# A change to a kernel

A Trainium2 kernel in raw Bass. Each change is traced through the code before it is run; then its result is given, and at the end why.

## The inputs

From the reference program:

~~~python
D_MODEL = 1024
BATCH = 1
SEQ = 256
DEPTH = 1
MLA_HEADS = 8
QK_NOPE_DIM = 64
QK_ROPE_DIM = 32
QK_HEAD_DIM = QK_NOPE_DIM + QK_ROPE_DIM
V_HEAD_DIM = 64
Q_LORA_RANK = 256
KV_LORA_RANK = 128
ROPE_THETA = 10000.0
Q_BLOCK = 128
MLA_OUT = MLA_HEADS * V_HEAD_DIM
MLA_IN = Q_LORA_RANK + KV_LORA_RANK + QK_ROPE_DIM
RWKV_HEADS = 8
RWKV_HEAD_DIM = 64
RWKV_DIM = RWKV_HEADS * RWKV_HEAD_DIM
DECAY_LORA = 64
ICLR_LORA = 64
VRES_LORA = 32
GATE_LORA = 128
RWKV_GN_EPS = 64e-5
RWKV_IN = 3 * RWKV_DIM + DECAY_LORA + ICLR_LORA + GATE_LORA
N_IN = MLA_IN + RWKV_IN
MIX_DIM = MLA_OUT + RWKV_DIM
N_EXPERTS = 32
TOP_K = 4
D_FF_EXPERT = D_MODEL
SWIGLU_LIMIT = 7.0
SWIGLU_ALPHA = 1.702
EXPERT_BLOCK = 128
DEEPNORM_ALPHA = (2 * DEPTH) ** 0.25
DEEPNORM_BETA = (8 * DEPTH) ** -0.25
LN_EPS = 1e-5
RMS_EPS = 1e-6
DEPTH_2 = 2
D_MIX = D_MODEL
HEAD_DIM = 64
FOX_WIDTH = D_MIX // 4
DIL_WIDTH = D_MIX // 4
HGRN_WIDTH = D_MIX // 2
FOX_HEADS = FOX_WIDTH // HEAD_DIM
HGRN_EXPAND = 128
def setup_inputs(seed=0):
    out = dict(first_inputs(seed))
    for name, value in second_inputs(seed + 1).items():
        if name != "x":
            out[name + "_2"] = value
    return out
def setup_inputs(seed=0):
    import zlib
    import numpy as np
    out = dict(_drawn_inputs(seed))
    spreads = {}
    factors = {'q_norm_g': 3.226,
     'kv_norm_g': 3.079,
     'mla_out_g': 2.913,
     'rwkv_w2': 4.918,
     'rwkv_a2': 3.145,
     'rwkv_k_k': 5.948,
     'rwkv_k_a': 5.257,
     'rwkv_gn_g': 4.098,
     'rwkv_gn_b': 4.517,
     'router_b': 3.451,
     'exp_b1': 7.83,
     'exp_b2': 5.177,
     'ffn1_norm_2': 4.718,
     'mix_norm_2': 4.033,
     'hgrn_lower_bounds_2': 32.443,
     'hgrn_out_norm_2': 24.764,
     'ffn2_norm_2': 5.658,
     'final_norm_2': 8.212}
    for name, (base, spread) in spreads.items():
        noise = np.random.default_rng([zlib.crc32(name.encode()), seed]).standard_normal(out[name].shape)
        drawn = base * np.exp(spread * noise) if base else spread * noise
        out[name] = jnp.asarray(drawn.astype(out[name].dtype))
    for name, factor in factors.items():
        out[name] = (out[name] * factor).astype(out[name].dtype)
    return out
~~~

## The kernel

This version passes the check below. Parts that the changes do not touch are left out, as marked.

~~~python
from contextlib import ExitStack
import numpy as np
import concourse.bass as bass
from concourse import mybir
ALU = mybir.AluOpType
ACT = mybir.ActivationFunctionType
F32 = mybir.dt.float32
F32R = mybir.dt.float32r
I32 = mybir.dt.int32
U8 = mybir.dt.uint8
AX_X = mybir.AxisListType.X
P = 128
T = 256
TT = T // P
D = 1024
DC = D // P
ALPHA = 2.0 ** 0.25
HEADS = 8
NOPE, ROPE, VDIM = 64, 32, 64
QK = NOPE + ROPE
QLORA, KVLORA = 256, 128
RW = 512
HP = RW // P
# ... lines 24 to 27 left out
E = 32
# ... lines 29 to 36 left out
RING = 12
RING2 = 4
SLOT = 2048
ADA_UNITS, IN_UNITS = 24, 8
# ... lines 41 to 44 left out
ADA_THIRD = ADA_UNITS // 3
ORDER = ([("ada0", n, n) for n in range(ADA_THIRD)] + [("in", n, (8 + n) % RING) for n in range(IN_UNITS)]
         + [("ada1", n, (n + 4) % 8) for n in range(ADA_THIRD)] + [("ada2", n, (n + 4) % 8) for n in range(ADA_THIRD)]
         + [("wo", n, slot) for n, slot in enumerate(WO_SLOTS)])
UNIT = {(kind, n): u for u, (kind, n, _) in enumerate(ORDER)}
SLOT_OF = [slot for _, _, slot in ORDER]
U_EXP = len(ORDER)
SCRATCH = 8
# ... lines 53 to 60 left out
PI_3 = float(np.float32(TWO_PI - PI_1 - PI_2))
ROUND = 1.5 * 2.0 ** 23
NEG = -1.0e30
ABSENT = -3.0e38
TAKEN = -3.3e38
H_ON_ACT = 5
X_ON_POOL = 5
def shape_constants():
    i = np.arange(P)
    f = np.float32
    base, rwkv = {}, {}
    base["ident"] = np.eye(P)
    base["ones"] = np.ones((P, P))
# ... lines 74 to 90 left out
        sel[h, h] = 1
        sel[32 + h, h] = 1
# ... lines 93 to 99 stand in the diff
    col[QK:, 0] = np.stack([-inv, inv], 1).reshape(-1)
    base["freq_mla"] = col
    inv = (np.float32(500000.0) ** (-np.arange(0, 16, 2, dtype=f) / f(16))).astype(f)
# ... lines 103 to 122 left out
    at, where = 0, {}
    for name, a in parts.items():
        where[name] = (at, a.shape[1])
# ... lines 126 to 128 left out
BASE_AT, BASE_N = columns(BASE_PARTS)
# ... lines 130 to 137 left out
    at, out = base, {}
# ... lines 139 to 146 left out
class Steps:
    def __init__(self, engine, sem, own):
        self.engine, self.sem, self.own, self.count = engine, sem, own, {}
    def tell(self, ins, name):
        self.count[name] = self.count.get(name, 0) + 1
        ins.then_inc(self.sem(name), 1)
    def step(self, ins, name=None):
        name = name or self.own
        self.tell(ins, name)
        self.engine.wait_ge(self.sem(name), self.count[name])
# ... lines 157 to 162 left out
        self.block = self.nc.Block()
        self.block.__enter__()
        return self
    def sem(self, name):
        return self.pool[self.names.setdefault(name, len(self.names))]
# ... lines 168 to 174 left out
def build(nc, A, out, stop=None):
    with ExitStack() as ctx:
        names = {}
        def sb(name, shape, dt=F32, where=ctx, align=32):
            names[name] = names.get(name, 0) + 1
            if names[name] > 1:
                name = f"{name}_{names[name]}"
            return where.enter_context(nc.sbuf_tensor(name, shape, dt, align_bytes=align))
        xT = sb("xT", [P, DC, T])
        hT = sb("hT", [P, DC, T])
        base = sb("base", [P, BASE_N])
# ... lines 186 to 188 left out
        ring = sb("ring", [P, RING, SLOT], where=to_experts, align=1024)
        bank = [ctx.enter_context(nc.psum_tensor(f"bank{i}", [P, 512], F32)) for i in range(8)]
# ... lines 191 to 196 left out
        used = ctx.enter_context(nc.semaphore("ring_units_used"))
# ... lines 198 to 202 left out
        ident, ones, heads64 = const("ident"), const("ones"), const("heads64")
        def par(name, c=0, n=1):
            return params[:, AT[name] + c:AT[name] + c + n]
        def slot3(k, c):
            return ring[:, k, :].rearrange("p (c n) -> p c n", c=c)
        def load_unit(sp, kind, n, src, c=None):
            u = UNIT[(kind, n)]
            if released_before(u):
                sp.wait_ge(used, released_before(u))
            slot = SLOT_OF[u]
            sp.dma_start(slot3(slot, c) if c else ring[:, slot, :], src).then_inc(loaded[slot], 16)
# ... lines 214 to 220 left out
        def sum_ada(pe, third, b, units=range(ADA_THIRD)):
            for n in units:
                unit_ready(pe, f"ada{third}", n)
                for j in range(4):
                    ins = nc.tensor.matmul(b[32 * j:32 * j + 32, :], c_wide[:, n, :], ring[:, unit_slot(f"ada{third}", n), 512 * j:512 * j + 512],
                                           start=(n == 0), stop=(n == ADA_THIRD - 1), skip_group_check=True)
                ins.then_inc(used, 1)
            return ins
# ... lines 229 to 235 left out
            return w[:, c0:c0 + n].rearrange("(c p) n -> p c n", p=P)
        block1 = ctx.enter_context(ExitStack())
# ... lines 238 to 243 stand in the diff
        mla = block1.enter_context(ExitStack())
        q_lat = sb("q_lat", [P, 2, T], where=mla)
# ... lines 246 to 248 left out
        tab = sb("tab", [P, 4, T], where=mla)
        w_uk = sb("w_uk", [P, HEADS * NOPE], where=mla)
        w_uv = sb("w_uv", [P, HEADS * VDIM], where=mla)
        own_rows, partner_rows, turn_rows = slice(NOPE, QK), slice(QK, P), slice(NOPE, P)
# ... lines 253 to 268 left out
        q_all, tmp = (ring[:, SCRATCH + 2 * j, :].rearrange("p (h t) -> p h t", t=T) for j in range(2))
        k_all = ring[0:QK, SCRATCH + 1, :].rearrange("p (h t) -> p h t", t=T)
        with ExitStack() as c1, Stage(nc, pool) as S:
# ... lines 272 to 289 left out
            roots = sb("latent_roots", [P, 2, T], where=c1)
# ... lines 291 to 379 left out
            def _(dve):
# ... lines 381 to 408 left out
                dst, bias = mod_third(0)
# ... lines 410 to 453 left out
            def _(pe):
                pe.wait_ge(sem("base_loaded"), 16)
                pe.wait_ge(sem("rows_loaded"), 16)
                nc.tensor.transpose(bank[1][:, 0:N_B], rows[0:N_B, 1, :], ident[0:N_B, 0:N_B]).then_inc(sem("params_turned"), 1)
                nc.tensor.transpose(bank[0][:, 0:N_A], rows[0:N_A, 0, :], ident[0:N_A, 0:N_A]).then_inc(sem("params_turned"), 1)
# ... lines 459 to 471 left out
                for n in range(N_TILES):
# ... lines 473 to 475 left out
                    if n == 6:
# ... lines 477 to 479 left out
                        nc.tensor.matmul(bank[6][:, T:2 * T], ones, squares[:, 2, :], start=True, stop=True).then_inc(sem("latent_sums"), 1)
                    for k, (w, h) in enumerate(parts_of([part[:, n % 3, :, :] for part in w_parts], h_parts)):
                        for c in range(DC):
# ... lines 483 to 485 left out
                            if k == 0 and c == 0 and n >= 4 and n % 2 == 0:
                                ins.then_inc(used, 1)
                    ins.then_inc(sem("tile_ready"), 1)
                pe.wait_ge(sem("tile_ready"), N_TILES)
                pe.sem_inc(used, 1)
        if stop == "inproj":
            return
# ... lines 493 to 499 stand in the diff
                    if h >= 2:
                        pe.wait_ge(sem("masked"), h - 1)
# ... lines 502 to 504 left out
                def turn(h):
                    pe.wait_ge(sem("probs_scaled"), h + 1)
                    if h >= 2:
                        pe.wait_ge(sem("turned_taken"), h - 1)
# ... lines 509 to 511 left out
                def values(h):
                    pe.wait_ge(sem("turned_taken"), h + 1)
                    if h >= 4 and h % 2 == 0:
                        pe.wait_ge(sem("out_taken"), h // 2 - 1)
                    o = bank[4 + h // 2 % 2][64 * (h % 2):64 * (h % 2) + 64, :]
                    nc.tensor.matmul(o[:, 0:T], v(h, 0), S.turned[:, h % 2, 0:T], start=True, stop=False, skip_group_check=True)
                    nc.tensor.matmul(o[:, P:T], v(h, 1), S.turned[:, h % 2, T:T + P], start=False, stop=True,
                                     skip_group_check=True).then_inc(sem("out_ready"), 1)
# ... lines 520 to 522 left out
                for h in range(n):
                    if h + 2 < n:
                        scores(h + 2)
# ... lines 526 to 531 stand in the diff
                def soften(h):
                    b = h % 2
# ... lines 534 to 536 left out
                    st.step(nc.vector.tensor_tensor(S.masked[:, b, :], bank[b][:, 0:3 * P], mask, ALU.add), "masked")
# ... lines 538 to 551 left out
                    st.tell(nc.vector.tensor_copy(dst(pair), bank[4 + pair % 2][:, 0:T]), "out_taken")
# ... lines 553 to 563 left out
            def scalar(act, st, S, after_two):
                sem = S.sem
                def exps(h):
# ... lines 567 to 570 left out
                    for a in range(TT):
                        at = slice(AT_KEYS[a], AT_KEYS[a] + KEYS[a])
                        st.tell(nc.scalar.activation(S.probs[:, b, at], S.masked[:, b, at], ACT.Exp, bias=S.shift[:, b, a:a + 1],
                                                     scale=scale, accum_out=S.den[:, b, a:a + 1]), "probs_ready")
# ... lines 575 to 586 left out
            S.masked = sb("masked", [P, 2, 3 * P], where=where)
            S.probs = sb("probs", [P, 2, 3 * P], where=where)
            S.turned = sb("turned", [P, 2, 3 * P], where=where)
            S.peak = sb("peak", [P, 2, TT], where=where)
            S.shift = sb("shift", [P, 2, TT], where=where)
            S.den = sb("den", [P, 2, TT], where=where)
# ... lines 593 to 600 stand in the diff
            PAIRS = HEADS // 2
            def heads_of(i):
                return slice(2 * i, 2 * i + 2)
# ... lines 604 to 606 left out
            def _(sp):
                sp.dma_start(lora[0:64, :], A["rwkv_w2"][0]).then_inc(recurrence_in, 16)
                sp.dma_start(lora[64:128, :], A["rwkv_a2"][0]).then_inc(recurrence_in, 16)
                sp.dma_start(g2[:, :], A["rwkv_g2"][0]).then_inc(recurrence_in, 16)
            @S.block.tensor
            def _(pe):
                def pair(i):
                    if i >= 2:
                        pe.wait_ge(sem("q_taken"), i - 1)
# ... lines 616 to 625 left out
                def other_pairs():
                    for i in range(2, PAIRS):
                        pair(i)
                    for a in range(TT):
                        nc.tensor.matmul(bank[2 + a][:, :], kv_lat[:, P * a:P * a + P], w_uv[:, :], start=True, stop=True).then_inc(sem("v_ready"), 1)
                def before_turns():
# ... lines 632 to 639 stand in the diff
                att_pe(pe, S,
# ... lines 641 to 656 stand in the diff
                def take(i):
                    act.wait_ge(sem("q_ready"), i + 1)
                    st.tell(nc.scalar.activation(q_all[:, heads_of(i), :], pairs_of(bank[6 + i % 2][:, :]), ACT.Copy), "q_taken")
                    act.wait_ge(sem("k_ready"), i + 1)
                    st.tell(nc.scalar.activation(k_all[0:NOPE, heads_of(i), :], pairs_of(bank[4 + i % 2][0:NOPE, :]), ACT.Copy), "k_taken")
# ... lines 662 to 681 stand in the diff
                def rotate(i):
                    dve.wait_ge(sem("q_taken"), i + 1)
                    own, partner, turned = (b[r, heads_of(i), :] for b, r in ((q_all, own_rows), (q_all, partner_rows), (tmp, own_rows)))
                    nc.vector.tensor_tensor(turned, partner, tab[partner_rows, 3:4, :].to_broadcast([ROPE, 2, T]), ALU.mult)
# ... lines 686 to 706 stand in the diff
        rwkv = block1.enter_context(ExitStack())
        rc = sb("rwkv_const", [P, RWKV_N], where=rwkv)
# ... lines 709 to 724 left out
        with ExitStack() as c4, Stage(nc, pool) as S:
            sem = S.sem
            sig, csum, iclr, e2, e0, e1, kk, sq = ring_scratch
# ... lines 728 to 730 left out
            def _(sp):
                sp.dma_start(rc[:, :], A["const_rwkv"]).then_inc(sem("const_loaded"), 16)
                sp.dma_start(wo_first[:, :, :], wo_rows(0)).then_inc(wo_first_loaded, 16)
                for n in range(ADA_THIRD):
                    load_ada(sp, 2, n)
            @S.block.tensor
            def _(pe):
# ... lines 738 to 741 left out
                for m in range(HP):
                    nc.tensor.matmul(bank[2 + m // 2][:, T * (m % 2):T * (m % 2) + T], lora[64:128, P * m:P * m + P], ps[64:128, 12, :],
                                     start=True, stop=True).then_inc(sem("iclr_ready"), 1)
                for m in range(HP):
# ... lines 746 to 752 stand in the diff
                    ins = nc.tensor.matmul(bank[4 + j][:, :], heads64, sq[:, 512 * j:512 * j + 512], start=True, stop=True)
                ins.then_inc(sem("bonus_ready"), 1)
# ... lines 755 to 757 left out
                for which, src, need in order:
# ... lines 759 to 769 left out
                    if which == 3:
                        pe.wait_ge(sem("mod_rows_ready"), 1)
# ... lines 772 to 777 stand in the diff
                for m in range(HP):
                    act.wait_ge(sem("decay_ready"), m // 2 * 2 + 2)
                    ins = nc.scalar.activation(sig[:, T * m:T * m + T], bank[m // 2][:, T * (m % 2):T * (m % 2) + T], ACT.Sigmoid,
                                               bias=par("rwkv_w0", m))
                st.tell(ins, "acts_done")
                for m in range(HP):
                    act.wait_ge(sem("iclr_ready"), m // 2 * 2 + 2)
                    ins = nc.scalar.activation(iclr[:, T * m:T * m + T], bank[2 + m // 2][:, T * (m % 2):T * (m % 2) + T], ACT.Sigmoid,
                                               bias=par("rwkv_a0", m))
                st.tell(ins, "acts_done")
                act.wait_ge(sem("gate_ready"), 1)
# ... lines 789 to 795 stand in the diff
                st.tell(nc.scalar.activation(e2, csum, ACT.Exp, scale=EXP_M05), "exps")
                st.tell(nc.scalar.activation(e0, e0, ACT.Exp, scale=-EXP_M05), "exps")
                for n in range(8):
                    which = (3, 0, 1, 2)[n // 2]
                    act.wait_ge(sem("nat_ready"), n + 1)
                    st.tell(nc.scalar.activation(nat[:, which, n % 2, :], bank[n % 4][:, :], ACT.Copy), "nat_taken")
# ... lines 802 to 810 stand in the diff
                st.step(nc.vector.tensor_tensor(e0, csum, sig, ALU.subtract), "csum_ready")
                dve.wait_ge(sem("acts_done"), 2)
# ... lines 813 to 830 left out
                dst, bias = mod_third(1)
# ... lines 832 to 836 left out
        with ExitStack() as c5, Stage(nc, pool) as S:
# ... lines 838 to 863 left out
            def _(sp):
                sp.wait_ge(sem("ta_ready"), 1)
                load_unit(sp, "wo", 0, wo_rows(1), 2)
                for n in range(8):
                    k = (n + 4) % 8
                    sp.wait_ge(used, UNIT[("ada2", n)] + 1)
                    sp.dma_start(ring[:, k, :], A["exp_w1"][0, 0, P * k:P * k + P, :]).then_inc(loaded[k], 16)
            @S.block.gpsimd
            def _(gps):
                gps.wait_ge(sem("low_ready"), 2)
                for n, b in enumerate(LEVELS):
                    for q in range(2):
                        if n:
                            gps.wait_ge(sem("x_ready"), 2 * (n - 1) + q + 1)
                        nc.gpsimd.tensor_tensor(low_b[:, 8 * q:8 * q + 8, :], low[:, 8 * q:8 * q + 8, :],
                                                rconst(f"lower{b}").unsqueeze(1).to_broadcast([P, 8, CH]), ALU.mult
                                                ).then_inc(sem("low_b_ready"), 1)
# ... lines 881 to 1081 left out
            def _(dve):
# ... lines 1083 to 1100 left out
                    st.step(nc.vector.tensor_tensor(inv_t[:, part, :], inv_t[:, part, :], eight("same"), ALU.add), "inv_ready")
# ... lines 1102 to 1104 left out
                    st.step(nc.vector.tensor_tensor(inv[:, part, :], inv[:, part, :], eight("same"), ALU.add), "inv_grown")
# ... lines 1106 to 1140 left out
                dst, bias = mod_third(2)
# ... lines 1142 to 1147 left out
        with ExitStack() as c6, Stage(nc, pool) as S:
            sem = S.sem
            o = hT[:, 4:8, :]
            sq = sb("sq", [P, HP, T], where=c6)
# ... lines 1152 to 1154 left out
            def _(sp):
                for n in (1, 2):
                    load_unit(sp, "wo", n, wo_rows(n + 1), 2)
# ... lines 1158 to 1179 left out
                    pe.wait_ge(sem("roots"), j + 1)
# ... lines 1181 to 1183 left out
            def _(act):
                for j in range(2):
                    act.wait_ge(sem("centered"), j + 1)
                    nc.scalar.activation(square_pairs[j], pairs[j], ACT.Square).then_inc(sem("squares"), 1)
                for j in range(2):
                    act.wait_ge(sem("vars"), j + 1)
                    nc.scalar.activation(square_pairs[j], bank[6 + j][:, :], ACT.Sqrt, bias=64e-5, scale=1.0 / 64).then_inc(sem("roots"), 1)
            @S.block.vector
            def _(dve):
                st = Steps(dve, sem, "dve_step")
                for j in range(2):
                    dve.wait_ge(sem("means"), j + 1)
                    st.tell(nc.vector.scalar_tensor_tensor(pairs[j], bank[4 + j][:, :], -1.0 / 64, pairs[j], ALU.mult, ALU.add), "centered")
                for j in range(2):
                    dve.wait_ge(sem("squares"), j + 1)
                    st.step(nc.vector.tensor_tensor(pairs[j], pairs[j], flat(gate[:, 2 * j:2 * j + 2, :]), ALU.mult))
                for j in range(2):
                    dve.wait_ge(sem("roots"), j + 1)
                    st.step(nc.vector.reciprocal(square_pairs[j], square_pairs[j]))
                    st.step(nc.vector.tensor_tensor(pairs[j], pairs[j], square_pairs[j], ALU.mult))
                    nc.vector.tensor_tensor(pairs[j], pairs[j], flat(bonus[:, 2 * j:2 * j + 2, :]), ALU.add)
# ... lines 1205 to 1208 left out
        def layer_norm(S, x, root, sq, banks, total=None):
            sem = S.sem
            mean, var = bank[banks[0]][:, 0:T], bank[banks[1]][:, 0:T]
            def tensor(pe):
                if total is not None:
                    pe.wait_ge(sem("x_added"), 1)
                    nc.tensor.matmul(mean, ones, total, start=True, stop=True).then_inc(sem("mean_ready"), 1)
# ... lines 1216 to 1225 left out
            def scalar(act):
                for j in range(4):
                    act.wait_ge(sem("centered"), j + 1)
                    nc.scalar.activation(sq[:, 2 * j:2 * j + 2, :], x[:, 2 * j:2 * j + 2, :], ACT.Square).then_inc(sem("squares"), 1)
                act.wait_ge(sem("var_ready"), 1)
                nc.scalar.activation(root, var, ACT.Sqrt, bias=1e-5, scale=1.0 / D).then_inc(sem("root_ready"), 1)
# ... lines 1232 to 1249 left out
        with ExitStack() as c7, Stage(nc, pool) as S:
            sem = S.sem
            sq = h_nat[:, :, :].rearrange("p a (c t) -> p (a c) t", t=T)
            root = sb("root", [P, T], where=c7)
# ... lines 1254 to 1257 left out
            x_gain = sb("x_gain", [P, 2, DC], where=c7)
# ... lines 1259 to 1261 left out
            work = sb("work", [P, TT, E], where=c7)
            chosen = sb("chosen", [P, TT, E], F32R, where=c7)
            chosen_f = chosen[:, :, :].bitcast(F32)
            top = sb("top", [P, TT, 8], where=c7)
            total_gate = sb("total_gate", [P, TT], where=c7)
            most = sb("most", [P, 4], where=c7)
            limits = sb("limits", [P, 3], where=c7)
            first_exp = sb("first_exp", [P, 1], where=c7)
            before_r = sb("before_r", [P, P], F32R, where=c7)
            ones_r = sb("ones_r", [P, P], F32R, where=c7)
            b = sb("b", [P, F_E + D // 2], where=c7)
            ln_pe, ln_act, ln_dve = layer_norm(S, xT, root[:, :], sq, (2, 3), total[:, :])
            @S.block.sync
            def _(sp):
                sp.wait_ge(sem("b_loaded"), 128)
                for k in range(8):
                    sp.dma_start(ring_odd[:, k, :], A["exp_w1"][0, 1, P * k:P * k + P, :]).then_inc(loaded_odd[k], 16)
                for n in (2, 3, 0, 1):
                    if 8 + n in WO_SLOTS:
                        sp.wait_ge(used, UNIT[("wo", WO_SLOTS.index(8 + n))] + 1)
                    sp.dma_start(slot3(8 + n, 2), A["exp_w2"][0, 0, T * n:T * n + T, :].rearrange("(x p) n -> p x n", p=P)
                                 ).then_inc(loaded[8 + n], 16)
            @S.block.tensor
            def _(pe):
# ... lines 1286 to 1294 left out
                pe.sem_inc(used, 2)
# ... lines 1296 to 1304 left out
                for c in range(DC):
                    if c < H_ON_ACT:
                        pe.wait_ge(sem("h_ready"), c + 1)
                    else:
                        pe.wait_ge(sem("h_ready_dve"), c - H_ON_ACT + 1)
# ... lines 1310 to 1322 left out
                nc.tensor.matmul(bank[5][:, E:2 * E], before_r[:, :], chosen[:, 1, :], start=True, stop=False)
                nc.tensor.matmul(bank[5][:, E:2 * E], ones_r[:, :], chosen[:, 0, :], start=False, stop=True)
                nc.tensor.matmul(bank[5][:, 2 * E:3 * E], ones_r[:, :], chosen[:, 0, :], start=True, stop=False)
                nc.tensor.matmul(bank[5][:, 2 * E:3 * E], ones_r[:, :], chosen[:, 1, :], start=False, stop=True).then_inc(sem("ranks_ready"), 1)
            @S.block.gpsimd
            def _(gps):
                gps.wait_ge(sem("x_gain_ready"), 1)
                for c in range(X_ON_POOL):
                    gps.wait_ge(sem("h_ready"), c + 1)
                    nc.gpsimd.tensor_scalar(xT[:, c, :], xT[:, c, :], x_gain[:, 0, c:c + 1], x_gain[:, 1, c:c + 1], ALU.mult, ALU.add)
            @S.block.scalar
            def _(act):
                act.dma_start(w_r[:, :, :], A["router_w"][0].rearrange("(c p) e -> p c e", p=P)).then_inc(sem("router_loaded"), 16)
                act.dma_start(b_r[:, :], A["router_b"].to_broadcast([P, E])).then_inc(sem("router_loaded"), 16)
# ... lines 1337 to 1341 left out
                for j in range(2):
                    nc.scalar.activation(xT[:, 4 * j:4 * j + 4, :], xT[:, 4 * j:4 * j + 4, :], ACT.Copy, scale=ALPHA).then_inc(sem("x_scaled"), 1)
                nc.scalar.activation(before_r[:, :], const("before"), ACT.Copy)
                nc.scalar.activation(ones_r[:, :], ones, ACT.Copy).then_inc(sem("rank_parts"), 1)
                act.wait_ge(sem("b_loaded"), 128)
                nc.scalar.activation(b_parts[:, :], b[:, :], ACT.Copy).then_inc(sem("b_rounded"), 1)
                ln_act(act)
                nc.scalar.activation(first_exp[:, :], ones[:, 0:1], ACT.Exp)
                act.wait_ge(sem("h_gain_ready"), 1)
                for c in range(H_ON_ACT):
                    act.wait_ge(sem("scaled"), c // 2 + 1)
                    nc.scalar.activation(hT[:, c, :], xT[:, c, :], ACT.Identity, bias=h_gain[:, 1, c:c + 1], scale=h_gain[:, 0, c:c + 1]).then_inc(sem("h_ready"), 1)
                act.wait_ge(sem("groups_ready"), 1)
                nc.scalar.activation(groups[:, :], bank[4][:, 0:T], ACT.Copy).then_inc(sem("groups_taken"), 1)
                for n in range(4):
                    if n == 3:
                        act.wait_ge(sem("shifted_logits"), 1)
                        nc.scalar.activation(work[:, :, :], work[:, :, :], ACT.Exp).then_inc(sem("exp_ready"), 1)
                    act.wait_ge(sem("h_turned"), n + 1)
                    nc.scalar.activation(h_nat[:, n // 2, 512 * (n % 2):512 * (n % 2) + 512], bank[n % 2][:, :], ACT.Copy).then_inc(sem("h_turned_taken"), 1)
                act.wait_ge(sem("x_gain_ready"), 1)
                for c in range(X_ON_POOL, DC):
                    act.wait_ge(sem("h_ready_dve"), c - H_ON_ACT + 1)
                    nc.scalar.activation(xT[:, c, :], xT[:, c, :], ACT.Identity, bias=x_gain[:, 1, c:c + 1], scale=x_gain[:, 0, c:c + 1])
            @S.block.vector
            def _(dve):
                st = Steps(dve, sem, "dve_step")
                nc.vector.tensor_tensor(h_gain[:, 0, :], par("ln1_g", 0, DC), mod[:, 32:40], ALU.mult)
                st.step(nc.vector.tensor_tensor(h_gain[:, 1, :], par("ln1_b", 0, DC), mod[:, 32:40], ALU.mult))
# ... lines 1371 to 1409 left out
                st.step(nc.vector.tensor_tensor(work[:, :, :], scores, wide(top[:, :, 0:1]), ALU.subtract), "shifted_logits")
# ... lines 1411 to 1418 left out
                dve.wait_ge(sem("exp_ready"), 1)
# ... lines 1420 to 1426 left out
        PAIRS = E // 2
        LAST = PAIRS - 1
        with ExitStack() as c8:
# ... lines 1430 to 1439 left out
            with nc.Fori(0, n_passes) as p, Stage(nc, pool) as S:
                sem = S.sem
                @S.block.sync
                def _(sp):
# ... lines 1444 to 1462 left out
                    for k in range(8):
                        sp.wait_ge(used, p * (8 * E) + (8 * E + (U_EXP - 16 + k + 1)))
                        src = A["exp_w2"][0, E - 2 + k // 4, T * (k % 4):T * (k % 4) + T, :]
                        sp.dma_start(slot3(k, 2), src.rearrange("(x p) n -> p x n", p=P)).then_inc(loaded[k], 16)
                    with sp.If(p < n_passes - 1):
                        for k in range(8):
                            sp.wait_ge(used_down, p * (4 * E) + (4 * (E - 2) + k + 1))
                            sp.dma_start(ring[:, k, :], A["exp_w1"][0, 0, P * k:P * k + P, :]).then_inc(loaded[k], 16)
# ... lines 1471 to 1473 left out
                def _(pe):
# ... lines 1475 to 1495 left out
                    def up(e, side, i):
                        if not isinstance(e, int) or e:
                            pe.wait_ge(sem("up_taken"), e)
                        pe.wait_ge(sem("chosen"), e + 1)
                        for b in range(2):
                            nc.tensor.matmul(bank[b][:, :], choose[:, side, :], b_parts[:, 512 * b:512 * b + 512],
                                             start=True, stop=False, skip_group_check=True)
                        for c in range(DC):
                            if side == 0 and c % 4 == 0:
                                pe.wait_ge(sem("xt_taken"), e + c // 4 + 1)
                            up_landed(c, side, i)
                            for q, at, b in ((0, 0, 0), (3, 64, 1), (1, 0, 1), (2, 64, 0)):
                                ins = nc.tensor.matmul(bank[b][at:at + SLOTS, :], xt[:, c, SLOTS * side:SLOTS * side + SLOTS],
                                                       (ring, ring_odd)[side][:, c, 512 * q:512 * q + 512], start=False, stop=(c == DC - 1), skip_group_check=True)
                            ins.then_inc(used, 1)
# ... lines 1511 to 1582 left out
                            nc.scalar.activation(xt[:, 4 * n:4 * n + 4, :].rearrange("p c s -> p (c s)"), bank[4 + n][:, :], ACT.Copy).then_inc(sem("xt_taken"), 1)
# ... lines 1584 to 1750 left out
        root = sb("root", [P, T])
# ... lines 1752 to 1761 left out
        masked = sb("masked", [P, 2, 3 * P])
        probs = sb("probs", [P, 2, 3 * P])
        turned = sb("turned", [P, 2, 3 * P])
# ... lines 1765 to 1774 left out
        tmp = silu[:, :, :].rearrange("p g (a t) -> p (g a) t", a=2)
# ... lines 1776 to 1827 left out
                nc.scalar.activation(root[:, :], total, ACT.Sqrt, bias=1e-6, scale=1.0 / D).then_inc(sem(f + "root"), 1)
            def turn_root(dve):
                dve.wait_ge(sem(f + "root"), 1)
# ... lines 1831 to 1845 left out
        def opening(S, f):
# ... lines 1847 to 1849 left out
            def tensor(pe):
                pe.wait_ge(sem("halves_added"), 2)
                for c in range(2):
                    ins = nc.tensor.matmul(mean, ones, halves[:, c, :], start=(c == 0), stop=(c == 1))
                ins.then_inc(sem("mean_ready"), 1)
                for c in range(4):
                    pe.wait_ge(sem("pairs_added"), c // 2 + 1)
                    ins = nc.tensor.matmul(var, ones, squares[:, 4 * (c // 2) + c % 2, :], start=(c == 0), stop=(c == 3))
                ins.then_inc(sem("var_ready"), 1)
            def scalar(act):
# ... lines 1860 to 1865 left out
                for c in range(DC):
                    act.wait_ge(sem("scaled"), c // 2 + 1)
                    nc.scalar.activation(h_parts[0][:, c, :], xT[:, c, :], ACT.Identity, bias=open_gain[:, 1, c:c + 1],
                                         scale=open_gain[:, 0, c:c + 1]).then_inc(sem(f + "h_high"), 1)
# ... lines 1870 to 1909 left out
        def ffn(S, f, L, base_unit, norm_name, first, flip, update, after, tables=None, opens=None):
# ... lines 1911 to 2072 left out
        def mixing(S, f, L, base_unit, flip, update):
# ... lines 2074 to 2086 left out
            def _(gps):
                gps.wait_ge(sem(f + "total"), 1)
                nc.gpsimd.memset(at_[:, :, :, :], 0.0).then_inc(sem(f + "cleared"), 1)
            @S.block.tensor
            def _(pe):
# ... lines 2092 to 2124 left out
                def partner(j):
# ... lines 2126 to 2134 left out
                        pe.wait_ge(sem(f + "rotated"), 2)
                    if h >= 2:
                        pe.wait_ge(sem(f + "masked"), h - 1)
# ... lines 2138 to 2148 left out
                        pe.wait_ge(sem(f + "turned_taken"), h)
# ... lines 2150 to 2152 left out
                def values(h):
                    pe.wait_ge(sem(f + "turned_taken"), h + 1)
# ... lines 2155 to 2163 left out
                    nc.tensor.matmul(o[:, P:T], v(1), turned[:, h % 2, T:T + P], start=False, stop=True,
                                     skip_group_check=True).then_inc(sem(f + "values"), 1)
# ... lines 2166 to 2257 left out
                pe.wait_ge(sem(f + "masked"), 7)
# ... lines 2259 to 2267 left out
                pe.wait_ge(sem(f + "masked"), 8)
# ... lines 2269 to 2393 left out
                def rotate(j):
                    q = qk[:, 4 + 2 * j:6 + 2 * j, :]
                    dve.wait_ge(sem(f + "partners"), j + 1)
                    st.step(nc.vector.tensor_tensor(tmp[:, 2 * j:2 * j + 2, :], pair(bk[2][:, :]), sin2, ALU.mult), f + "partner_taken")
                    st.step(nc.vector.tensor_tensor(q, q, cos2, ALU.mult))
                    st.tell(nc.vector.tensor_tensor(q, q, tmp[:, 2 * j:2 * j + 2, :], ALU.add), f + "rotated")
# ... lines 2400 to 2546 left out
                        ins = nc.vector.tensor_scalar(part_[:, :, :], const("ones")[:, 0:DC].unsqueeze(2).to_broadcast([P, DC, FOX_ROWS]), 0.0, None, ALU.mult)
# ... lines 2548 to 2589 left out
            def _(pe):
                for c in range(DC):
                    if c % 4 == 0:
                        pe.wait_ge(sem("squares"), c // 4 + 1)
                    ins = nc.tensor.matmul(bank[0][:, 0:T], ones, sq[:, c, :], start=(c == 0), stop=(c == DC - 1))
                ins.then_inc(sem("total_ready"), 1)
                for n in range(4):
                    for j in range(4):
                        c = 4 * (n // 2) + j
                        pe.wait_ge(sem("h_ready"), c + 1)
                        ins = nc.tensor.transpose(bank[1 + n][:, P * j:P * j + P], hT[:, c, P * (n % 2):P * (n % 2) + P], ident)
                    ins.then_inc(sem("y_turned"), 1)
            @S.block.scalar
            def _(act):
                for j in range(2):
                    nc.scalar.activation(sq[:, 4 * j:4 * j + 4, :], xT[:, 4 * j:4 * j + 4, :], ACT.Square).then_inc(sem("squares"), 1)
                act.wait_ge(sem("total_ready"), 1)
                nc.scalar.activation(root[:, :], bank[0][:, 0:T], ACT.Sqrt, bias=1e-6, scale=1.0 / D).then_inc(sem("root_ready"), 1)
                for n in range(4):
                    act.wait_ge(sem("y_turned"), n + 1)
                    nc.scalar.activation(y[:, n % 2, 512 * (n // 2):512 * (n // 2) + 512], bank[1 + n][:, :], ACT.Copy).then_inc(sem("y_ready"), 1)
            @S.block.vector
            def _(dve):
                st = Steps(dve, sem, "dve_step")
                dve.wait_ge(sem("root_ready"), 1)
                st.step(nc.vector.reciprocal(root[:, :], root[:, :]))
                for c in range(DC):
                    st.tell(nc.vector.scalar_tensor_tensor(hT[:, c, :], xT[:, c, :], par("final_norm_2", c), root[:, :], ALU.mult, ALU.mult), "h_ready")
            @S.block.sync
            def _(sp):
                for n in range(4):
                    sp.wait_ge(sem("y_ready"), n + 1)
                    cols = slice(512 * (n // 2), 512 * (n // 2) + 512)
                    sp.dma_start(out_rows[:, n % 2, cols], y[:, n % 2, cols]).then_inc(sem("stored"), 16)
                sp.wait_ge(sem("stored"), 64)
# ... lines 2625 to 2637 left out
    return np.concatenate([np.asarray(a, np.float32) for a in parts.values()], 1)
# ... lines 2639 to 2654 left out
~~~

## The check

Each version is built for the chip and then run in the instruction-level simulator with its race detector on. The run must end, and the outputs must be finite and agree with the reference within bounds. A version can fail by a data race, a semaphore race, a deadlock, NaN or inf, wrong values, a read of memory that it has not written, or a refusal by the build. The simulator fills memory that was never written with NaN and refuses most reads of bytes that still belong to an earlier tile.

## Change 1, to the kernel above

~~~diff
--- before.py
+++ after.py
@@ -93,7 +93,6 @@
     base["pick_head"] = sel.reshape(P, -1)
     base["before"] = (i[:, None] < i[None])
     base["slot"] = np.tile(np.arange(SLOTS), (P, 1))
-    base["rev"] = np.tile(E - np.arange(E), (P, 1))
     inv = (np.float32(10000.0) ** (-np.arange(0, ROPE, 2, dtype=f) / f(ROPE))).astype(f)
     col = np.zeros((P, 1))
     col[NOPE:QK, 0] = np.repeat(inv, 2)
@@ -238,6 +237,7 @@
         ps = sb("ps", [P, RWT, T], where=block1)
         c_wide = sb("c_wide", [P, DC, 32], where=block1)
         mod_rows = sb("mod_rows", [P, 512], where=block1)
+        out_root = sb("out_root", [P, T], where=block1)
         w_kv = sb("w_kv", [P, DC, KVLORA + NOPE], where=block1)
         w_kv_flat = w_kv[:, :, :].rearrange("p c n -> p (c n)")
         lora, g2 = w_kv_flat[:, 0:RW], w_kv_flat[:, RW:2 * RW]
@@ -493,7 +493,7 @@
         KEYS = (P, T)
         AT_KEYS = (0, P)
         def attention(n, scale):
-            def tensor(pe, S, lhs, rhs, v, queries_ready, before_turns):
+            def tensor(pe, S, lhs, rhs, v, queries_ready, before_turns, after_turn):
                 sem = S.sem
                 def scores(h):
                     queries_ready(h)
@@ -526,6 +526,7 @@
                     if h:
                         values(h - 1)
                     turn(h)
+                    after_turn(h)
                 values(n - 1)
             def vector(dve, st, S, mask, dst, after_softening):
                 sem = S.sem
@@ -593,8 +594,10 @@
         with ExitStack() as c3, Stage(nc, pool) as S:
             sem = S.sem
             sq = sb("sq", [P, 4, T], where=c3)
-            root = sb("root", [P, T], where=c3)
-            kk_raw, kk_root = ring[:, SCRATCH + 3, 0:1024], ring[:, SCRATCH + 3, 1024:2048]
+            kk_inv = sb("kk_inv", [P, T], where=c3)
+            first_rows = sb("first_rows", [P, 2], where=c3)
+            spread = sb("spread", [P, P], where=c3)
+            kk_raw, kk_squares = ring[:, SCRATCH + 3, 0:1024], ring[:, SCRATCH + 3, 1024:2048]
             v_nat = sb("v_nat", [P, TT, HEADS * VDIM], where=c3)
             attention_buffers(S, c3)
             att_pe, att_dve, att_act = attention(HEADS, float(QK ** -0.5))
@@ -632,8 +635,22 @@
                     other_pairs()
                     pe.wait_ge(sem("v_taken"), TT)
                     pe.wait_ge(sem("k_taken"), PAIRS)
+                def after_turn(h):
+                    if h == 0:
+                        pe.wait_ge(sem("q_taken"), PAIRS)
+                    elif h < ADA_THIRD:
+                        sum_ada(pe, 1, bank[6], range(h - 1, h))
+                    if h == HEADS - 2:
+                        pe.wait_ge(sem("kk_squares"), 1)
+                        for m in range(HP):
+                            ins = nc.tensor.matmul(bank[7][32 * m:32 * m + 32, 0:T], heads64[:, 0:P:4], kk_squares[:, T * m:T * m + T], start=True, stop=True,
+                                                   skip_group_check=True)
+                        ins.then_inc(sem("kk_sums"), 1)
                 def queries_ready(h):
-                    pe.wait_ge(sem("rotated"), h // 2 + 1)
+                    if h < 4:
+                        pe.wait_ge(sem("rotated"), h // 2 + 1)
+                    else:
+                        pe.wait_ge(sem("rotated_later"), h // 2 - 1)
                     pe.wait_ge(sem("k_taken"), h // 2 + 1)
                 pair(0)
                 pair(1)
@@ -641,16 +658,21 @@
                        lambda h, a: q_all[0:QK, h, P * a:P * a + P],
                        lambda h, keys: k_all[:, h, 0:keys],
                        lambda h, a: v_nat[:, a, VDIM * h:VDIM * h + VDIM],
-                       queries_ready, before_turns)
+                       queries_ready, before_turns, after_turn)
+                sum_ada(pe, 1, bank[6], range(ADA_THIRD - 1, ADA_THIRD))
                 pe.wait_ge(sem("out_squares"), 1)
-                pe.wait_ge(sem("q_taken"), PAIRS)
+                pe.wait_ge(sem("masked"), HEADS)
                 for c in range(4):
-                    ins = nc.tensor.matmul(bank[6][:, 0:T], ones, sq[:, c, :], start=(c == 0), stop=(c == 3))
+                    ins = nc.tensor.matmul(bank[0][:, 0:T], ones, sq[:, c, :], start=(c == 0), stop=(c == 3))
                 ins.then_inc(sem("sums"), 1)
-                pe.wait_ge(sem("kk_squares"), 1)
-                pe.wait_ge(sem("out_taken"), PAIRS)
-                for j in range(2):
-                    nc.tensor.matmul(bank[5 + 2 * j][:, :], heads64, kk_root[:, 512 * j:512 * j + 512], start=True, stop=True).then_inc(sem("kk_sums"), 1)
+                pe.wait_ge(sem("kk_inverted"), 1)
+                pe.wait_ge(sem("turned_taken"), HEADS)
+                for m in range(HP):
+                    r = slice(32 * m, 32 * m + 32)
+                    ins = nc.tensor.matmul(bank[2 + m // 2][:, T * (m % 2):T * (m % 2) + T], spread[r, :], kk_inv[r, :], start=True, stop=True,
+                                           tile_position=(32 * m, 0))
+                    if m % 2:
+                        ins.then_inc(sem("kk_spread"), 1)
             @S.block.scalar
             def _(act):
                 st = Steps(act, sem, "act_step")
@@ -662,20 +684,35 @@
                 def take_others():
                     for i in range(2, PAIRS):
                         take(i)
+                    for a in range(TT):
+                        act.wait_ge(sem("v_ready"), a + 1)
+                        st.tell(nc.scalar.activation(v_nat[:, a, :], bank[2 + a][:, :], ACT.Copy), "v_taken")
+                    act.wait_ge(sem("kk_made"), 1)
+                    st.tell(nc.scalar.activation(kk_squares, kk_raw, ACT.Square), "kk_squares")
                 nc.scalar.activation(ps[0:64, 12, :], ps[0:64, 12, :], ACT.Tanh)
                 nc.scalar.activation(ps[:, 13, :], ps[:, 13, :], ACT.Sigmoid)
                 for i in range(2):
                     take(i)
                 att_act(act, st, S, take_others)
+                act.wait_ge(sem("kk_sums"), 1)
+                st.tell(nc.scalar.activation(kk_inv[:, :], bank[7][:, 0:T], ACT.Sqrt), "kk_roots")
                 act.wait_ge(sem("out_taken"), PAIRS)
                 st.tell(nc.scalar.activation(sq[:, :, :], hT[:, 0:4, :], ACT.Square), "out_squares")
-                act.wait_ge(sem("kk_made"), 1)
-                st.tell(nc.scalar.activation(kk_root, kk_raw, ACT.Square), "kk_squares")
                 act.wait_ge(sem("sums"), 1)
-                st.tell(nc.scalar.activation(root[:, :], bank[6][:, 0:T], ACT.Sqrt, bias=1e-6, scale=1.0 / 512), "roots")
-                act.wait_ge(sem("kk_sums"), 2)
-                for j in range(2):
-                    nc.scalar.activation(kk_root[:, 512 * j:512 * j + 512], bank[5 + 2 * j][:, :], ACT.Sqrt)
+                st.tell(nc.scalar.activation(out_root[:, :], bank[0][:, 0:T], ACT.Sqrt, bias=1e-6, scale=1.0 / 512), "roots")
+            @S.block.gpsimd
+            def _(gps):
+                for i in range(2, PAIRS):
+                    gps.wait_ge(sem("q_taken"), i + 1)
+                    own, partner, turned = (b[r, heads_of(i), :] for b, r in ((q_all, own_rows), (q_all, partner_rows), (tmp, own_rows)))
+                    nc.gpsimd.tensor_tensor(turned, partner, tab[partner_rows, 3:4, :].to_broadcast([ROPE, 2, T]), ALU.mult)
+                    nc.gpsimd.tensor_tensor(own, own, tab[own_rows, 2:3, :].to_broadcast([ROPE, 2, T]), ALU.mult).then_inc(sem("turned_queries"), 1)
+                    gps.wait_ge(sem("turned_queries"), i - 1)
+                    nc.gpsimd.tensor_tensor(own, own, turned, ALU.add).then_inc(sem("rotated_later"), 1)
+                    if i == 2:
+                        for m in range(HP):
+                            ins = nc.gpsimd.tensor_scalar(kk_raw[:, T * m:T * m + T], ps[:, 4 + m, :], par("rwkv_k_k", m), None, ALU.mult)
+                        ins.then_inc(sem("kk_made"), 1)
             @S.block.vector
             def _(dve):
                 st = Steps(dve, sem, "dve_step")
@@ -686,21 +723,22 @@
                     st.step(nc.vector.tensor_tensor(own, own, tab[own_rows, 2:3, :].to_broadcast([ROPE, 2, T]), ALU.mult))
                     st.tell(nc.vector.tensor_tensor(own, own, turned, ALU.add), "rotated")
                 def after_softening(h):
-                    if h < PAIRS:
-                        rotate(h)
                     if h == 1:
-                        for a in range(TT):
-                            dve.wait_ge(sem("v_ready"), a + 1)
-                            st.tell(nc.vector.tensor_copy(v_nat[:, a, :], bank[2 + a][:, :]), "v_taken")
+                        rotate(1)
+                for j in range(2):
+                    ins = nc.vector.tensor_reduce(first_rows[:, j:j + 1], ident[:, 16 * j:P:32], AX_X, ALU.add)
+                st.step(ins)
+                nc.vector.tensor_copy(spread[:, :].rearrange("p (j x) -> p j x", j=2), first_rows[:, :].unsqueeze(2).to_broadcast([P, 2, 64]))
                 rotate(0)
                 att_dve(dve, st, S, const("causal3"), lambda pair: hT[:, pair, :], after_softening)
-                for m in range(HP):
-                    ins = nc.vector.tensor_scalar(kk_raw[:, T * m:T * m + T], ps[:, 4 + m, :], par("rwkv_k_k", m), None, ALU.mult)
-                st.tell(ins, "kk_made")
+                dve.wait_ge(sem("kk_roots"), 1)
+                st.step(nc.vector.tensor_scalar(kk_inv[:, :], kk_inv[:, :], 1e-12, None, ALU.max))
+                st.tell(nc.vector.reciprocal(kk_inv[:, :], kk_inv[:, :]), "kk_inverted")
                 dve.wait_ge(sem("roots"), 1)
-                st.step(nc.vector.reciprocal(root[:, :], root[:, :]))
-                for c in range(4):
-                    nc.vector.scalar_tensor_tensor(hT[:, c, :], hT[:, c, :], par("mla_out_g", c), root[:, :], ALU.mult, ALU.mult)
+                nc.vector.reciprocal(out_root[:, :], out_root[:, :])
+                for j in range(2):
+                    dve.wait_ge(sem("kk_spread"), j + 1)
+                    nc.vector.tensor_tensor(kk_raw[:, 512 * j:512 * j + 512], kk_raw[:, 512 * j:512 * j + 512], bank[2 + j][:, :], ALU.mult)
         if stop == "mla":
             return
         mla.close()
@@ -746,7 +784,6 @@
                     ins = nc.tensor.matmul(bank[4 + m // 2][:, T * (m % 2):T * (m % 2) + T], g2[:, P * m:P * m + P], ps[:, 13, :],
                                            start=True, stop=True)
                 ins.then_inc(sem("gate_ready"), 1)
-                sum_ada(pe, 1, bank[6])
                 pe.wait_ge(sem("rk_ready"), 1)
                 pe.wait_ge(sem("gate_taken"), 1)
                 for j in range(2):
@@ -772,6 +809,12 @@
                         for k in range(4):
                             ins = nc.tensor.transpose(bank[7][:, P * k:P * k + P], mod_rows[:, P * k:P * k + P], ident)
                         ins.then_inc(sem("mod_turned"), 1)
+            @S.block.gpsimd
+            def _(gps):
+                nc.gpsimd.tensor_tensor(hT[:, 0:4, :], hT[:, 0:4, :], out_root[:, :].unsqueeze(1).to_broadcast([P, 4, T]), ALU.mult).then_inc(sem("out_normed"), 1)
+                gps.wait_ge(sem("out_normed"), 1)
+                for c in range(4):
+                    nc.gpsimd.tensor_scalar(hT[:, c, :], hT[:, c, :], par("mla_out_g", c), None, ALU.mult)
             @S.block.scalar
             def _(act):
                 st = Steps(act, sem, "act_step")
@@ -789,7 +832,6 @@
                 for j in range(2):
                     ins = nc.scalar.activation(flat(gate[:, 2 * j:2 * j + 2, :]), bank[4 + j][:, :], ACT.Copy)
                 st.tell(ins, "gate_taken")
-                act.wait_ge(used, UNIT[("ada1", ADA_THIRD - 1)] + 1)
                 st.tell(nc.scalar.activation(mod_rows[:, :], bank[6][:, :], ACT.Copy), "mod_rows_ready")
                 act.wait_ge(sem("csum_ready"), 2)
                 st.tell(nc.scalar.activation(e1, csum, ACT.Exp, scale=-EXP_M05), "exps")
@@ -802,9 +844,6 @@
             @S.block.vector
             def _(dve):
                 st = Steps(dve, sem, "dve_step")
-                st.step(nc.vector.tensor_scalar(sq, sq, 1e-12, None, ALU.max))
-                st.step(nc.vector.reciprocal(sq, sq))
-                st.step(nc.vector.tensor_tensor(kk, kk, sq, ALU.mult))
                 dve.wait_ge(sem("const_loaded"), 16)
                 dve.wait_ge(sem("acts_done"), 1)
                 st.step(nc.vector.tensor_tensor_scan(csum, rconst("no_start"), sig, 0.0, ALU.mult, ALU.add), "csum_ready")
~~~

### Trace

1. Hunks in order.
- The constant `rev` is removed, so later `base` columns shift.
- `out_root` [P, T] is added in `block1`.
- `tensor` gains `after_turn`, called after `turn(h)`.
- In c3, `root` goes; `kk_inv`, `first_rows` and `spread` arrive; `kk_root` becomes `kk_squares`.
- PE: `sum_ada(1)` moves into c3 (bank 6); the kk sums go to bank 7; `rotated_later` is waited on; `sums` goes to bank 0; spread matmuls write banks 2 and 3 with `tile_position`.
- ACT: takes the `v_nat` copies, squares kk inside `take_others`, writes `kk_inv` and `out_root`.
- New GpSimd block: rotates pairs 2 and 3, writes `kk_raw`.
- DVE: builds `spread`, inverts, scales `kk_raw` from banks 2 and 3.
- c4: `sum_ada` and its `used` wait are removed, a GpSimd block normalises `hT[:, 0:4, :]`, three DVE steps go.

2. `rev`. No printed line uses `const("rev")`; the router lines that could are left out. Offsets come from `columns(BASE_PARTS)` by name, so the shift is absorbed.

3. Rotation counts. DVE increments `rotated` in `rotate(0)` and `rotate(1)`: total 2. PE waits 1 for h=0,1 and 2 for h=2,3. For h=4,5 it waits `rotated_later` ≥ 1, for h=6,7 ≥ 2; GpSimd gives 1 after i=2 and 2 after i=3. Counts match. `rotate(1)` follows softening of h=1, which needs only scores 0 and 1, so `scores(2)` is released.

4. GpSimd rotation, read after write. At i=2 the first instruction writes `turned` (tmp partitions 64..95) from `partner` (partitions 96..127) and increments nothing. The second writes `own` and increments `turned_queries`; the wait is ≥ 1, then the add reads both. At i=3 the wait is ≥ 2. Is `turned` complete when the second instruction signals? The Trainium skill, "GPSIMD Engine Reference", states that each core runs its instructions in order and that completion needs all eight cores. The second instruction's completion therefore follows every core's share of the first, and the wait covers both writes. The DVE `rotate` has the same shape with `st.step` on the second instruction. All operands are SBUF, legal for GpSimd. The first instruction moves data from partitions 96.. to 64..; whether the builder accepts that on this engine, the Trainium skill does not say.

5. `kk_raw`. GpSimd writes four 256-column slices of ring slot 11 and increments `kk_made` on the last. `tmp` is slot `SCRATCH + 2` = 10, `q_all` slot 8, `k_all` slot 9: no overlap. `ps[:, 4 + m, :]` comes from the previous stage. ACT waits `kk_made` before the Square, and PE waits `kk_squares` at h=6. Cycle? `kk_made` needs `q_taken` ≥ 3, told by `take(2)` earlier in `take_others`. The v copies need `v_ready`, which `other_pairs` gives before `before_turns` waits on `v_taken`. No loop forms.

6. Banks 6 and 7. The q pairs use `bank[6 + i % 2]`; `after_turn(0)` waits `q_taken` ≥ 4 before any later write, so both are free. Units: h=1..7 give n=0..6, the call after `att_pe` gives n=7, `start` at n=0 per quadrant. The kk sums start in bank 7, leaving bank 6's bits alone. The ada1 slots (n+4)%8 lie in 0..7, away from scratch 8..11. The lines that issue the ada1 loads are left out. `used` keeps its order: ada1's eight increments still follow the "in" units. In c4, `bank[6]` is read by ACT in a later stage, and no printed matmul there writes bank 6.

7. kk sums, values. `heads64[:, 0:P:4]` has 32 columns: 0..15 select head rows 0..63, 16..31 select 64..127. Output partition 32m+j holds chunk m's sum for head j//16; all 128 partitions × 256 columns are written. These are column tiles, which may share a bank. ACT waits `kk_sums` before the Sqrt; DVE waits `kk_roots`, steps the max, tells `kk_inverted`.

8. `spread`. `ident[:, 0:P:32]` sums to 1 where p%32 = 0; `ident[:, 16:P:32]` where p%32 = 16. `st.step(ins)` orders the reduces before the copy. So `spread[32m, 0:64]` = 1 and `spread[32m+16, 64:128]` = 1, and the matmul gives `kk_inv[32m]` on partitions 0..63, `kk_inv[32m+16]` on 64..127. The values are right. The copy has no increment, yet `kk_inverted` comes from a far later DVE instruction, after several steps, and PE waits for it.

9. Bank 0 for `sums`. Scores use banks 0 and 1; `masked` ≥ 8 means DVE has read all scores. ACT reads after `sums`. `sq` is covered by `out_squares`, itself after `out_taken` ≥ 4. Ordered.

10. Spread matmuls, loop by hand.
- m=0: row tile 0, bank 2, columns 0..255, partitions 0..127, no increment.
- m=1: row tile 32, bank 2, columns 256..511, increments `kk_spread` to 1.
- m=2: row tile 64, bank 3, columns 0..255.
- m=3: row tile 96, bank 3, columns 256..511, `kk_spread` to 2.
Readers on other engines are kept apart: `turned_taken` ≥ 8 and `v_taken` ≥ 2 precede, and DVE reads bank 2 at ≥ 1 while PE writes only bank 3. Is anything between m=0 and m=1? No wait stands in the loop. The Trainium skill, "TensorE: Matmul & The Clock Gate", says matmuls in distinct row groups run concurrently, starting about 4 ns apart; in-order start and end does not prevent overlap. The Trainium skill, "PSUM — Partial Sum Buffer", says different row tiles cannot access one bank at the same time, that software must synchronise them, and that two such writes of one tiling mode into one bank × quadrant raise the collision error at 4 or more fp32 columns. Here both write all four quadrants of bank 2 with 256 columns each, and disjoint columns do not help. The pair m=2, m=3 repeats this in bank 3. This is an unordered PSUM bank conflict on every schedule.

11. Remaining places. DVE's final multiply takes one PSUM input and follows `kk_spread`; ACT's read of `kk_raw` ended before `kk_sums`, which is upstream. The `out_root` reciprocal waits `roots` and is read a stage later. In c4, `out_normed` orders the two GpSimd passes over `hT`. `kk` there aliases the ring bytes the old code scaled, now scaled in c3; the removed steps carried no cross-engine wait. SBUF grows by about 1.5 KiB per partition, and the total cannot be formed.

12. Weighing. Semaphore counts, first writes and values close. The builder's handling of the GpSimd partition move and of tile (96, 0) is not shown, so no verdict rests on it. The certain fault is step 10: `tile_position=(0, 0)` and `(32, 0)` write bank 2 back to back with no semaphore. The version is expected to fail by a PSUM bank conflict at the m=1 spread matmul.

Verdict before the run: it fails with a data race (chance of passing: 22 in 100).

### Result

The version failed with a data race.

~~~text
RaceCondition: Serialization hazard (Pool instruction with Q7 core 0 reading SBUF partitions 64-79 then Pool instruction with Q7 core 4 reading SBUF partitions 64-79): the earlier instruction is Pool instruction #8 and engine Pool is only synchronized with Pool instructions through #7 when the current instruction issues; two Q7 cores both reading, or both writing, the same 16 SBUF partitions at the same time can corrupt data and hang the Pool engine (seen on trn2 hardware). Make the Pool engine wait for the earlier instruction's completion before it issues the current one.
Earlier instruction:
I-1309 :  PL TensorTensor wait:S[stage26]>=1 out=[dt.float32@ring_set+1590272:[[24576, 32], [1, 512]]] in=[dt.float32@ring_set+1590272:[[24576, 32], [1, 512]], dt.float32@ring_set+1594368:[[24576, 32], [1, 512]]] op=AluOpType.add  update:S[stage13]++1
Current instruction:
I-1310 :  PL TensorScalarPtr out=[dt.float32@ring_set+22528:[[24576, 128], [1, 256]]] in=[dt.float32@ps_set+1024:[[3584, 128], [1, 256]], dt.float32@params_set+93:[[256, 128], [1, 1]]] op0=AluOpType.mult reverse0=False op1=AluOpType.bypass reverse1=False apply_transpose=False is_tensor_scalar_addr=False is_scalar_tensor_tensor=False is_tensor_tensor_scan=False negate_second_output=False 
~~~

## Trying a fix

The message names Pool instruction #8, the add into `own`, whose operands start at partition 64, so Q7 core 0 reads 64-79. The current instruction is the first `kk_raw` `tensor_scalar`. It covers 128 partitions from 0, so core 4 reads 64-79. The wait on `turned_queries` covers only through #7, and nothing waits for #8. The change set this off by placing the new `kk_raw` loop behind the `rotated_later` add. The same slip returns after the loop: at i=3 core 0 reads `partner` from partition 96, which core 6 reads for `kk_raw`, and `q_taken` comes from ACT. A repair needs a Pool wait at each change of start partition. `rotated_later` and `kk_made` already mark those completions. The first wait, kept for both i, also closes the last add before c4's Pool work.

~~~diff
--- before.py
+++ after.py
@@ -710,8 +710,10 @@
                     gps.wait_ge(sem("turned_queries"), i - 1)
                     nc.gpsimd.tensor_tensor(own, own, turned, ALU.add).then_inc(sem("rotated_later"), 1)
+                    gps.wait_ge(sem("rotated_later"), i - 1)
                     if i == 2:
                         for m in range(HP):
                             ins = nc.gpsimd.tensor_scalar(kk_raw[:, T * m:T * m + T], ps[:, 4 + m, :], par("rwkv_k_k", m), None, ALU.mult)
                         ins.then_inc(sem("kk_made"), 1)
+                        gps.wait_ge(sem("kk_made"), 1)
             @S.block.vector
             def _(dve):
~~~

Pool now waits for `rotated_later` 1 before `kk_raw`, for `kk_made` 1 before pair 3, and for `rotated_later` 2 at the end. Each count is reached by an instruction already issued, so no loop of waits forms, and no space or value changes. The main risk is a fault hidden behind the first: the row tiles of the spread matmuls share banks 2 and 3, as step 10 says, and left-out lines may hold others. Chance of passing: 72 in 100.

The patched version failed with a data race.

~~~text
PsumBankConflict: PSUM bank conflict (core 0): PE WRITE(bank2) and the earlier PE WRITE(bank2) both use PSUM bank 2, partitions 0-31, and nothing orders them: the earlier instruction is PE instruction #612 and engine PE is only synchronized with PE instructions through #603. PSUM collision: two Tensor Engine matmuls from different row tiles (stationary operands at SBUF partitions 0 and 32, tiling mode 32x128) write the same PSUM bank quadrant (partitions 0-127 and 0-127) without ordering. The PE array runs different row tiles of one tiling mode concurrently; on trn2 this is NRT error 1004 (PSUM_COLLISION) at 4 or more fp32 columns per matmul and silently wrong sums at 1-2 columns. Order the two with a semaphore wait, or put them on different banks. (neuron-cc's scheduler fences such pairs, in a pass concourse does not run; Tile serializes the accesses to each PSUM bank.)
[cut]
~~~

### A second try, on top of the first

The first fault is gone: the Pool hazard is no longer reported, and the fault it hid now shows, the one of step 10. Earlier PE instruction #612, stationary operand at partition 0, is the m=0 spread matmul; the partition 32 operand is m=1. Both have 32 rows, 256 columns and all quadrants of bank 2, and PE is synchronised only through #603. The instruction lines are cut. The change's `kk_spread` loop has no wait, and m=2 and m=3 repeat the pair in bank 3. A repair can put the two on different banks, or complete one row tile before the next writes its bank. Waiting after each increment does so without more banks and leaves no two of these tiles in flight. All four must then increment `kk_spread`, so DVE's waits become 2 and 4. The kk sums in bank 7 use all 128 rows and lack the slip.

~~~diff
--- before.py
+++ after.py
@@ -672,6 +672,6 @@
                     ins = nc.tensor.matmul(bank[2 + m // 2][:, T * (m % 2):T * (m % 2) + T], spread[r, :], kk_inv[r, :], start=True, stop=True,
                                            tile_position=(32 * m, 0))
-                    if m % 2:
-                        ins.then_inc(sem("kk_spread"), 1)
+                    ins.then_inc(sem("kk_spread"), 1)
+                    pe.wait_ge(sem("kk_spread"), m + 1)
             @S.block.scalar
             def _(act):
@@ -740,5 +740,5 @@
                 nc.vector.reciprocal(out_root[:, :], out_root[:, :])
                 for j in range(2):
-                    dve.wait_ge(sem("kk_spread"), j + 1)
+                    dve.wait_ge(sem("kk_spread"), 2 * j + 2)
                     nc.vector.tensor_tensor(kk_raw[:, 512 * j:512 * j + 512], kk_raw[:, 512 * j:512 * j + 512], bank[2 + j][:, :], ALU.mult)
         if stop == "mla":
~~~

PE waits for 1, 2, 3 and 4, each reached by the matmul just issued, so both bank pairs are ordered and no loop of waits forms. DVE reads bank 2 at 2, after m=1, and bank 3 at 4, after m=3; PE has left each bank by then. No space changes. What remains is a further hidden fault, in c4's reuse of `hT` or banks, or in left-out lines. Chance of passing: 84 in 100.

The patched version passed the check.

The pass confirms the two patches together, not each wait alone and not a run on a chip. They cure both faults but order more than needed: the waits for 2 and 4 part no pair that shares a bank and give up the m=1/m=2 overlap. "Nothing waits for #8" is false, since PE waits on `rotated_later`. "Each change of start partition" is too wide: 96 to 64 passed unwaited. That c4 needed the last Pool wait is unproven.

## Why change 1 failed

Two Q7 cores must not both read, or both write, the same 16 partitions at once; the message gives this rule and says a trn2 chip can corrupt data or hang. Before the change these rotations and the `kk_raw` writes ran on VectorE. The second rule, from "PSUM — Partial Sum Buffer" of the Trainium skill and the second message, is that writes from different row tiles of one tiling mode that share a bank and quadrant need ordering. The old kk matmuls used all 128 rows, so they formed no row tiles.

The trace in hindsight. The forecast outcome was right, but by the second fault. Step 10's bank conflict is real and showed at the m=1 spread matmul once the Pool fault was mended; as the first failure, step 12's expectation is false. Steps 4 and 5 never paired the add with the `kk_raw` write behind it. Step 11's "about 1.5 KiB" leaves out the 32 `rev` columns taken from `base`: before alignment the growth within c3 is 1024 + 1024 + 8 + 512 − 1024 − 128 = 1416 bytes, and from the end of c3 until `block1` closes it is 896 bytes. The doubts of steps 4 and 12 are settled: the build accepts the partition move and tile (96, 0), both kept in the patched version. Steps 2 and 6 rested on left-out lines; step 11 guessed the alias of `kk`.

To carry over. When work moves to GpSimd, check each pair of Pool instructions, consecutive or not, in which different Q7 cores, counted from each operand's start partition, both read or both write the same 16 partitions, even in different tensors. An increment on the first, or on a Pool instruction between the two, orders them only if GpSimd waits on it, directly or through another engine, before issuing the second. A first failure elsewhere does not clear a conflict found in the trace.
